# A change to a kernel

A Trainium2 kernel in raw Bass. Each change is traced through the code before it is run; then its result is given, and at the end why.

## The inputs

From the reference program:

~~~python
D_MODEL = 1024
BATCH = 1
SEQ = 512
DEPTH = 2
GRID_W = 64
CTX_LEN = 256
HEAD_DIM = 64
SCALE = HEAD_DIM ** -0.5
ROPE_HALF = HEAD_DIM // 2
ROPE_FREQS = HEAD_DIM // 4
ROPE_THETA = 10000.0
Q_BLOCK = 128
A_HEADS = 8
A_KV_HEADS = 2
B_HEADS = 8
B_KV_HEADS = 2
WINDOW = 128
C_HEADS = 8
NA_ROWS = 8
NA_COLS = 16
D_HEADS = 8
DECAY_LORA = 64
ICLR_LORA = 64
GATE_LORA = 128
GN_EPS = 64e-5
RMS_EPS = 1e-6
NEG_INF = -1e30
FFN_HIDDEN = -(-8 * D_MODEL // (3 * 256)) * 256
A_Q = A_HEADS * HEAD_DIM
A_KV = A_KV_HEADS * HEAD_DIM
B_Q = B_HEADS * HEAD_DIM
B_KV = B_KV_HEADS * HEAD_DIM
C_W = C_HEADS * HEAD_DIM
D_W = D_HEADS * HEAD_DIM
EVEN_WIDTHS = (A_Q, A_KV, A_KV, B_Q, B_KV, B_KV)
EVEN_IN = A_Q + 2 * A_KV + B_Q + 2 * B_KV
EVEN_MIX = A_Q + B_Q
D_SHIFT_W = 3 * D_W + DECAY_LORA + ICLR_LORA + GATE_LORA
ODD_IN = 3 * C_W + D_SHIFT_W
ODD_MIX = C_W + D_W
N_EVEN = (DEPTH + 1) // 2
N_ODD = DEPTH // 2
_first_inputs = first_inputs
_narrow_inputs = first_inputs
N_MOD = 6
def setup_inputs(seed=0):
    out = dict(first_inputs(seed))
    for name, value in second_inputs(seed + 1).items():
        if name != "x":
            out[name + "_2"] = value
    return out
def setup_inputs(seed=0):
    import zlib
    import numpy as np
    out = dict(_drawn_inputs(seed))
    spreads = {}
    factors = {'rpb_c': 3.354, 'ln_x_b': 2.758, 'norm_g_2': 3.632, 'ssd_conv_b_2': 7.589, 'ssd_d_2': 8.0}
    for name, (base, spread) in spreads.items():
        noise = np.random.default_rng([zlib.crc32(name.encode()), seed]).standard_normal(out[name].shape)
        drawn = base * np.exp(spread * noise) if base else spread * noise
        out[name] = jnp.asarray(drawn.astype(out[name].dtype))
    for name, factor in factors.items():
        out[name] = (out[name] * factor).astype(out[name].dtype)
    return out
~~~

## The kernel

This version passes the check below. Parts that the changes do not touch are left out, as marked.

~~~python
from contextlib import ExitStack, contextmanager
from dataclasses import dataclass
import numpy as np
import concourse.bass as bass
from concourse import mybir
F32 = mybir.dt.float32
F32R = mybir.dt.float32r
ALU = mybir.AluOpType
ACT = mybir.ActivationFunctionType
AX = mybir.AxisListType.X
P = 128
D = 1024
KD = D // P
CTX = 256
LAT = 512
TOK = CTX + LAT
FF = 2816
FT = FF // P
HD = 64
EPS = 1e-6
NEG = -1e30
# ... lines 22 to 24 left out
def stage(nc, *names):
    sems = [nc.alloc_semaphore(f"{n}_{nc.next_id()}") for n in names]
    with nc.Block() as block:
        yield (block, *sems)
    nc.clear_and_free_semaphores(sems)
    nc.all_engine_barrier()
def memory(nc, ctx):
    def sb(name, shape, dt=F32):
        return ctx.enter_context(nc.sbuf_tensor(f"{name}_{nc.next_id()}", shape, dt))
    def ps(name, shape):
        return ctx.enter_context(nc.psum_tensor(f"{name}_{nc.next_id()}", shape, F32))
# ... lines 36 to 95 left out
        return min(a for _, a, _, _ in self.streams)
    @property
    def lo(self):
        return min(t0 for _, _, t0, _ in self.streams)
# ... lines 100 to 143 left out
def stream(nc, xT, ones, lay, h, hidden, phases, norms, source=None, taps=None, mu=None):
# ... lines 145 to 149 left out
    W = TOK + (8 if conv else 4)
    Z0 = {0: 2, CTX: CTX + 6} if conv else {0: 1, CTX: CTX + 3}
    MARGIN = 4 if conv else 2
# ... lines 153 to 159 left out
    with ExitStack() as ctx:
        sb, ps = memory(nc, ctx)
# ... lines 162 to 165 left out
        square = [sb(f"square{j}", [P, TOK]) for j in range(2)]
        squares, rstd = sb("squares", [P, TOK]), sb("rstd", [P, TOK])
        eps = sb("eps", [P, 1])
# ... lines 169 to 179 left out
        with stage(nc, *names) as (block, *sems):
# ... lines 181 to 191 left out
            def _(sp):
                def load(p, i, s):
                    for j in range(2):
                        if not (p.g0 == 0 and is_step(i, 0)):
                            sp.wait_ge(S["w_ready"], 2 * i + (2 * p.g0 + j - 1))
                        sp.dma_start(staged[:, 0:p.KT, j * P:(j + 1) * P],
                                     p.w[:, :, bass.ds(i * p.stride + p.cols[j], P)]).then_inc(w_landed[j], 16)
                for p in phases:
                    steps_in(sp, p, lambda i, s: load(p, i, s))
# ... lines 201 to 342 left out
            def _(dve):
# ... lines 344 to 384 left out
                def finish(p, i, s):
# ... lines 386 to 417 left out
                    if USED[p.kind] == "in_used":
# ... lines 419 to 425 left out
                        for j in range(2):
                            if p.kind == "conv":
# ... lines 428 to 431 left out
                                tap, bias = taps
# ... lines 433 to 485 left out
            def _(pool):
# ... lines 487 to 496 left out
                def store(p, i, s):
                    for j in range(p.tiles):
                        rows = p.dram[bass.ds(i * (p.tiles * P) + (p.rows + j * P if p.kind == "store" else j * P), p.kept), :]
# ... lines 500 to 532 left out
def load_tokens(nc, xT, ident, parts):
    jobs = [(src, t, c0 + t) for src, c0 in parts for t in range(0, src.shape[0], P)]
    with ExitStack() as ctx:
        sb, ps = memory(nc, ctx)
        rows = [sb(f"rows{i}", [P, D]) for i in range(len(jobs))]
        turned = [ps(f"turned{i}", [P, 4, P]) for i in range(4)]
# ... lines 539 to 541 left out
            def _(sp):
                for i, (src, t, _) in enumerate(jobs):
                    sp.dma_start(rows[i][:], src[t:t + P, :]).then_inc(rows_ready, 16)
# ... lines 545 to 557 left out
            def _(dve):
                for i, (_, _, c) in enumerate(jobs):
                    for g in range(2):
                        n = 2 * i + g
                        dve.wait_ge(turned_ready, n + 1)
                        nc.vector.tensor_copy(xT[:, 4 * g:4 * g + 4, c:c + P], turned[n % 4][:]).then_inc(turned_used, 1)
def opening(nc, tables, ident, packs, conds, tokens, xT, w, b_cols, modT):
# ... lines 565 to 567 left out
    with ExitStack() as ctx:
        sb, ps = memory(nc, ctx)
# ... lines 570 to 572 left out
        turned = [ps(f"turned{i}", [P, 4, P]) for i in range(4)]
        small = [ps(f"small{i}", [P, P]) for i in range(2)]
        sums = ps("sums", [P, 2 * KD, 2])
# ... lines 576 to 578 left out
        with stage(nc, *names) as (block, *sems):
# ... lines 580 to 627 left out
            def _(act):
                act.wait_ge(S["cleared"], len(conds))
                act.wait_ge(S["vec_used"], 1)
                for i, cond in enumerate(conds):
                    for b in range(2):
                        op = nc.scalar.activation(cond[:, :, b], packs[0][0][:, KD * (2 * i + b):KD * (2 * i + b + 1)], ACT.Silu)
                    op.then_inc(S["cond_ready"], 1)
            @block.gpsimd
            def _(pool):
                for cond in conds:
                    nc.gpsimd.memset(cond[:], 0.0).then_inc(S["cleared"], 1)
                for v in range(1, len(packs)):
                    for r, n, src in packs[v][1]:
                        pool.dma_start(vectors[v][r:r + n, :], src).then_inc(S[f"vec_loaded{v}"], 16)
                for dst, src in tables[1:]:
                    pool.dma_start(dst[:], src).then_inc(S["tables_loaded"], 16)
            @block.vector
            def _(dve):
# ... lines 646 to 650 left out
                for s in range(n_mod):
# ... lines 652 to 654 left out
                    for i in AFTER[s]:
                        for g in range(2):
                            n, c = 2 * i + g, tokens[i][1]
                            dve.wait_ge(S["turned_ready"], n + 1)
                            nc.vector.tensor_copy(xT[:, 4 * g:4 * g + 4, c:c + P], turned[n % 4][:]).then_inc(S["turned_used"], 1)
                dve.wait_ge(S["summed"], 1)
# ... lines 661 to 663 left out
def modulation_columns(nc, ident, jobs):
    with ExitStack() as ctx:
        sb, ps = memory(nc, ctx)
        rows = [sb(f"rows{i}", [P, P]) for i in range(len(jobs))]
        turned = [ps(f"turned{i}", [P, P]) for i in range(len(jobs))]
        with stage(nc, "rows_loaded", "turned_ready") as (block, rows_loaded, turned_ready):
            @block.sync
            def _(sp):
                for i, (src, _, _, n0) in enumerate(jobs):
                    n = 6 * KD - n0
                    for b in range(2):
                        sp.dma_start(rows[i][b * n:(b + 1) * n, :], src[b, n0 * P:6 * D].rearrange("(n p) -> n p", p=P)
                                     ).then_inc(rows_loaded, 16)
            @block.tensor
            def _(pe):
                pe.wait_ge(rows_loaded, 32 * len(jobs))
                for i, (_, _, _, n0) in enumerate(jobs):
                    n = 2 * (6 * KD - n0)
                    nc.tensor.transpose(turned[i][:, 0:n], rows[i][0:n, :], ident[0:n, 0:n]).then_inc(turned_ready, 1)
            @block.vector
            def _(dve):
                for i, (_, b_cols, modT, n0) in enumerate(jobs):
                    n = 6 * KD - n0
                    dve.wait_ge(turned_ready, i + 1)
                    for b in range(2):
                        nc.vector.tensor_tensor(modT[:, n0:6 * KD, b], turned[i][:, b * n:(b + 1) * n], b_cols[:, n0:6 * KD], ALU.add)
def rms_scale(nc, xT, ones, gain):
    with ExitStack() as ctx:
        sb, ps = memory(nc, ctx)
        square = sb("square", [P, KD, LAT])
        rstd, std, eps = sb("rstd", [P, LAT]), sb("std", [P, LAT]), sb("eps", [P, 1])
        total = ps("total", [P, LAT])
        lat = slice(CTX, TOK)
        with stage(nc, "squared_even", "squared_odd", "eps_set", "summed", "std_ready", "rstd_ready") as (
                block, squared_even, squared_odd, eps_set, summed, std_ready, rstd_ready):
            @block.scalar
            def _(act):
                for k in range(0, KD, 2):
                    nc.scalar.activation(square[:, k, :], xT[:, k, lat], ACT.Square).then_inc(squared_even, 1)
                act.wait_ge(eps_set, 1)
                act.wait_ge(summed, 1)
                nc.scalar.activation(std[:], total[:], ACT.Sqrt, bias=eps[:, 0:1], scale=1.0 / D).then_inc(std_ready, 1)
            @block.tensor
            def _(pe):
                for k in range(KD):
                    pe.wait_ge(squared_odd if k % 2 else squared_even, k // 2 + 1)
                    mm = nc.tensor.matmul(total[:], ones[:], square[:, k, :], start=(k == 0), stop=(k == KD - 1))
                mm.then_inc(summed, 1)
            @block.vector
            def _(dve):
                nc.vector.memset(eps[:], EPS).then_inc(eps_set, 1)
                for k in range(1, KD, 2):
                    nc.vector.tensor_tensor(square[:, k, :], xT[:, k, lat], xT[:, k, lat], ALU.mult).then_inc(squared_odd, 1)
                dve.wait_ge(std_ready, 1)
                nc.vector.reciprocal(rstd[:], std[:]).then_inc(rstd_ready, 1)
                dve.wait_ge(rstd_ready, 1)
# ... lines 720 to 722 left out
def store_tokens(nc, xT, ident, out):
    with ExitStack() as ctx:
        sb, ps = memory(nc, ctx)
        rows = [sb(f"rows{i}", [P, D]) for i in range(LAT // P)]
        turned = [ps(f"turned{i}", [P, 4, P]) for i in range(4)]
        with stage(nc, "turned_ready", "turned_used", "stored") as (block, turned_ready, turned_used, stored):
            @block.tensor
            def _(pe):
                for n in range(2 * LAT // P):
                    if n >= 4:
                        pe.wait_ge(turned_used, n - 3)
                    c = CTX + n // 2 * P
                    for k in range(4):
                        tr = nc.tensor.transpose(turned[n % 4][:, k, :], xT[:, n % 2 * 4 + k, c:c + P], ident[:])
                    tr.then_inc(turned_ready, 1)
            @block.vector
            def _(dve):
                for n in range(2 * LAT // P):
                    dve.wait_ge(turned_ready, n + 1)
                    nc.vector.tensor_copy(rows[n // 2][:, n % 2 * 512:n % 2 * 512 + 512], turned[n % 4][:]
                                          ).then_inc(turned_used, 1)
            @block.sync
            def _(sp):
                for i in range(LAT // P):
# ... lines 747 to 844 stand in the diff
    q0: int
    pieces: tuple
    keys: tuple
    edges: tuple = ()
    biased: int = -1
    @property
    def width(self):
        return P * len(self.keys)
def whole_tile(i, biased=False):
# ... lines 854 to 866 left out
def attention(nc, ident, heads, qk, q_row, k_row, per_kv, v, v_row, mix, mix_row, tiles, edge=None, sinks=None, near=None, beside=None, tables=()):
# ... lines 868 to 874 left out
    with ExitStack() as ctx:
        sb, ps = memory(nc, ctx)
# ... lines 877 to 885 left out
        ntop, total, share = ([sb(f"{n}{s}", [P, 1]) for s in range(2)] for n in ("ntop", "total", "share"))
        bias = [sb(f"bias{s}", [P, 14, HD]) for s in range(2)] if near is not None else None
# ... lines 888 to 897 left out
        with stage(nc, "q_loaded0", "q_loaded1", "kv_loaded0", "kv_loaded1", "bias_loaded0", "bias_loaded1", "w_loaded0", "w_loaded1",
# ... lines 899 to 920 left out
            def _(sp):
                def load_kv(g):
# ... lines 923 to 928 left out
                    sp.dma_start(vT[s][:], v[v_row + g * HD:v_row + (g + 1) * HD, :]).then_inc(kv_loaded[s], 16)
                def load_q(h):
# ... lines 931 to 935 left out
                    if near is not None:
                        after(sp, adjusted, (h - 1) * per_head)
                        for r in range(2):
                            sp.dma_start(bias[s][HD * r:HD * r + HD, :, :], near[h, :, 1 - r:15 - r, :]).then_inc(bias_loaded[s], 16)
# ... lines 940 to 942 left out
                for h in range(heads):
                    if h == 0:
                        load_kv(0)
                        load_q(0)
                        for table, origin in tables:
                            sp.dma_start(table[:], origin).then_inc(tables_loaded, 16)
# ... lines 949 to 1041 left out
            def _(dve):
# ... lines 1043 to 1052 left out
                def top(n):
# ... lines 1054 to 1056 left out
                    if sinks is not None:
                        nc.vector.tensor_copy(b[:, t.width:t.width + 1], sinks[:, h:h + 1]).then_inc(adjusted, 1)
                    for c, side in t.edges:
                        nc.vector.tensor_tensor(b[:, c:c + P], b[:, c:c + P], edge[:, side, :], ALU.add).then_inc(adjusted, 1)
# ... lines 1061 to 1069 left out
                def scale(n):
                    p = n % 2
                    dve.wait_ge(exp_ready, n + 1)
                    nc.vector.reciprocal(share[p][:], total[p][:]).then_inc(share_ready, 1)
# ... lines 1074 to 1082 left out
                if tables:
                    dve.wait_ge(tables_loaded, 16 * len(tables))
# ... lines 1085 to 1100 left out
            def _(act):
                def cast_k(g):
# ... lines 1103 to 1105 left out
                    nc.scalar.copy(k_hi[s][:], k_raw[s][:]).then_inc(k_hi_ready, 1)
                def cast_q(h):
# ... lines 1108 to 1110 left out
                    nc.scalar.mul(q2[s][:, lo:TOK], q_raw[s][:, lo:TOK], HD ** -0.5).then_inc(q_hi, 1)
                def copy_v(g, part):
# ... lines 1113 to 1116 left out
                    nc.scalar.copy(vrow[g % 2][:, ks, :], aux[:, 0:(ks.stop - ks.start) * HD]).then_inc(v_ready, 1)
# ... lines 1118 to 1125 left out
                def copy_probs(n):
# ... lines 1127 to 1130 left out
                    into = ctx_T[s][:, :, t.q0:t.q0 + P] if t.q0 < CTX else None
# ... lines 1132 to 1137 left out
                    for c, k, m in runs:
                        dst = into if into is not None else lat_T[s][:, k:k + m, t.q0 - CTX:t.q0 - CTX + P]
                        op = nc.scalar.copy(dst, probsT_ps[:, c * P:(c + m) * P].rearrange("p (k q) -> p k q", q=P))
                    op.then_inc(probsT_copied, 1)
                def copy_out(h, m, t0, tn):
# ... lines 1143 to 1146 left out
                    nc.scalar.copy(outT[s][:, t0:t0 + tn], out_ps[0:HD, 0:tn]).then_inc(out_copied, 1)
                def finish(h, q):
                    if lat0 and q == 1:
                        copy_out(h, 0, 0, CTX)
                    if q == QT - (2 if lat0 else 1):
                        copy_out(h, 1 if lat0 else 0, CTX, LAT)
# ... lines 1153 to 1171 left out
            def _(pool):
# ... lines 1173 to 1177 left out
                def store_out(h):
                    pool.wait_ge(out_copied, (h + 1) * (2 if lat0 else 1))
                    pool.dma_start(mix[mix_row + h * HD:mix_row + (h + 1) * HD, lo:TOK], outT[h % 2][:, lo:TOK]).then_inc(stored[h % 2], 16)
                for h in range(heads):
                    if h:
                        if beside:
                            store_mod(h - 1)
                        store_out(h - 1)
                if beside:
                    store_mod(heads - 1)
                store_out(heads - 1)
                for s in range(2):
# ... lines 1190 to 1199 stand in the diff
RW = 512
CH = 64
NCH = TOK // CH
def rwkv_features(nc, mixed, w2, a2, g2, cols, block_ones, reset_table, arrays, dec, bonus, gate, beside):
    reset, reset_src = reset_table
    (kk_c, ka_c, rk_c, w0_c, a0_c) = cols
    TILES = RW // P
    RATE = float(np.exp(-0.5))
    UNITS = 4
    w_mod, cond, mod_rows, _ = beside
# ... lines 1210 to 1212 left out
    with ExitStack() as ctx:
        sb, ps = memory(nc, ctx)
# ... lines 1215 to 1227 left out
        parts = ((0, 512), (512, 256))
        with stage(nc, "lora_loaded", "lora_ready", "loaded0", "loaded1", "reset_loaded", "kk_in", "kk_squared", "kk_summed", "kk_root",
# ... lines 1230 to 1237 left out
            loaded, sums, exps, four = (loaded0, loaded1), (sums0, sums1), (exps0, exps1), (four0, four1)
# ... lines 1239 to 1246 left out
            def _(sp):
# ... lines 1248 to 1250 left out
                def load(m):
# ... lines 1252 to 1321 left out
            def _(act):
                def squares(m):
                    act.wait_ge(kk_in, m + 1)
                    after(act, kk_summed, m)
                    nc.scalar.activation(sq[:], kk[m % 2][:], ACT.Square).then_inc(kk_squared, 1)
                def root(m):
                    act.wait_ge(kk_summed, m + 1)
                    nc.scalar.activation(nrm[m % 2][:], Z[:, 0:TOK], ACT.Sqrt).then_inc(kk_root, 1)
# ... lines 1330 to 1416 left out
            def _(pool):
                def store(m, d):
                    pool.wait_ge(four[d], m + 1)
                    pool.wait_ge(exps[d], m + 1)
                    for n, t in enumerate((alpha[d], beta[d], kappa[d], rho[d])):
                        pool.dma_start(arrays[d, n, m * P:(m + 1) * P, :], t[:]).then_inc(stored[d], 16)
                    pool.dma_start(dec[d, m * P:(m + 1) * P, :], wc[d][:]).then_inc(stored[d], 16)
# ... lines 1424 to 1444 left out
def rwkv_chunks(nc, ident, masks_table, arrays, mixed, dec, ys):
# ... lines 1446 to 1449 left out
    with ExitStack() as ctx:
        sb, ps = memory(nc, ctx)
        slots = lambda n, shape: [[sb(f"{n}{s}{d}", shape) for d in range(2)] for s in range(2)]
        two = lambda n, shape: [sb(f"{n}{d}", shape) for d in range(2)]
        ar, be, ka = slots("ar", [P, H, 2, CH]), slots("be", [P, H, CH]), slots("ka", [P, H, CH])
# ... lines 1455 to 1469 left out
        with stage(nc, *names) as (block, *sems):
# ... lines 1471 to 1474 left out
            eye = masks[:, 0, 9, :]
# ... lines 1476 to 1496 left out
            def _(sp):
                def heads(t, cols):
                    return t.rearrange("(h k) t -> k h t", k=P)[:, :, cols]
                def load(i, s, latent):
# ... lines 1501 to 1773 left out
        sb, ps = memory(nc, ctx)
        y = [[sb(f"y{s}{n}", [P, LAT]) for n in range(4)] for s in range(2)]
        total, centred, square, std, out = ([sb(f"{n}{s}", [P, LAT]) for s in range(2)]
                                            for n in ("total", "centred", "square", "std", "out"))
        eps = sb("eps", [P, 1])
# ... lines 1779 to 1786 left out
            def _(sp):
                def load(i, s, first):
                    if not first:
                        sp.wait_ge(ready, i - 1)
                    for n, src in enumerate((ys[0], ys[1], bonus, gate)):
                        sp.dma_start(y[s][n][:], src[bass.ds(i * P, P), :]).then_inc(loaded[s], 16)
                steps_of(sp, TILES, load)
            @block.tensor
            def _(pe):
                def step(i, s, first):
                    pe.wait_ge(total_ready, i + 1)
                    nc.tensor.matmul(mean_ps[s][:], block_ones[:], total[s][:], start=True, stop=True).then_inc(mean_ready, 1)
                    pe.wait_ge(square_ready, i + 1)
                    nc.tensor.matmul(var_ps[s][:], block_ones[:], square[s][:], start=True, stop=True).then_inc(var_ready, 1)
                steps_of(pe, TILES, step)
            @block.scalar
            def _(act):
                act.wait_ge(eps_set, 1)
                def step(i, s, first):
                    act.wait_ge(centred_ready, i + 1)
                    nc.scalar.activation(square[s][:], centred[s][:], ACT.Square).then_inc(square_ready, 1)
                    act.wait_ge(var_ready, i + 1)
                    nc.scalar.activation(std[s][:], var_ps[s][:], ACT.Sqrt, bias=eps[:, 0:1], scale=1.0 / HD).then_inc(std_ready, 1)
                steps_of(act, TILES, step)
# ... lines 1811 to 1833 left out
            def _(pool):
                def store(i, s, first):
                    pool.wait_ge(ready, i + 1)
                    pool.dma_start(mix[bass.ds(i * P + row0, P), CTX:TOK], out[s][:]).then_inc(stored[s], 16)
                steps_of(pool, TILES, store)
                for s in range(2):
                    pool.wait_ge(stored[s], 16 * TILES // 2)
# ... lines 1841 to 1845 left out
    jobs = [(m, d) for m in range(2) for d in range(2)]
    with ExitStack() as ctx:
        sb, ps = memory(nc, ctx)
# ... lines 1849 to 1937 left out
            def _(pool):
                for i, (m, d) in enumerate(jobs):
                    pool.wait_ge(ready, i + 1)
                    for n in range(3):
                        pool.dma_start(arrays[d, n, m * P:(m + 1) * P, :], outs[n][:]).then_inc(stored, 16)
                    pool.dma_start(dec[d, m * P:(m + 1) * P, :], wc[:]).then_inc(stored, 16)
                pool.wait_ge(stored, 64 * len(jobs))
# ... lines 1945 to 1948 left out
        sb, ps = memory(nc, ctx)
# ... lines 1950 to 2076 left out
                def store(i, s, latent, first):
                    pool.wait_ge(o_c, 2 * i + 2)
                    for d in range(2):
                        pool.dma_start(ys[d].rearrange("(h v) t -> v h t", v=GV)[:, :, bass.ds(order(i, d, latent) * CH, CH)],
                                       o[s][d][:]).then_inc(stored[s], 16)
# ... lines 2082 to 2086 left out
        sb, ps = memory(nc, ctx)
        y0, y1, r, square, std, out = ([sb(f"{n}{s}", [P, TOK]) for s in range(2)] for n in ("y0", "y1", "r", "sq", "std", "out"))
        eps = sb("eps", [P, 1])
        total = [ps(f"total{s}", [P, 1024]) for s in range(2)]
# ... lines 2091 to 2096 left out
            def _(sp):
                def load(i, s, first):
                    if not first:
                        sp.wait_ge(ready, i - 1)
                    for dst, src in ((y0[s], ys[0][bass.ds(i * P, P), :]), (y1[s], ys[1][bass.ds(i * P, P), :]),
                                     (r[s], proj[bass.ds(i * P + AB_R, P), :])):
                        sp.dma_start(dst[:], src).then_inc(loaded[s], 16)
                steps_of(sp, GH, load)
            @block.tensor
            def _(pe):
                def step(i, s, first):
                    pe.wait_ge(squared, i + 1)
                    for t0, tn in ((0, 512), (512, 256)):
                        mm = nc.tensor.matmul(total[s][:, t0:t0 + tn], ones[:], square[s][:, t0:t0 + tn], start=True, stop=True)
                    mm.then_inc(summed, 1)
                steps_of(pe, GH, step)
# ... lines 2113 to 2140 left out
            def _(pool):
                def store(i, s, first):
                    pool.wait_ge(ready, i + 1)
                    pool.dma_start(mix[bass.ds(i * P, P), :], out[s][:]).then_inc(stored[s], 16)
                steps_of(pool, GH, store)
                for s in range(2):
                    pool.wait_ge(stored[s], 16 * GH // 2)
def gmlp(nc, ident, ones, proj, spatial_w, spatial_b, gain, mix):
    G = 4
    NT = TOK // P
    parts = ((0, 512), (512, 256))
    with ExitStack() as ctx:
        sb, ps = memory(nc, ctx)
        u, v = sb("u", [P, G, TOK]), sb("v", [P, G, TOK])
        square = sb("square", [P, G, TOK])
        mean, std, vt = sb("mean", [P, TOK]), sb("std", [P, TOK]), sb("vt", [P, NT, P])
        w, wt, bias = sb("w", [P, G, P]), sb("wt", [P, G, P]), sb("bias", [P, G, P])
        eps = sb("eps", [P, 1])
        sums = ps("sums", [P, 1024])
        turned = ps("turned", [P, 1024])
# ... lines 2161 to 2166 left out
            def _(sp):
                for dst, row in ((v, AB_G), (u, AB_U)):
                    sp.dma_start(dst[:], proj[row:row + G * P, :].rearrange("(g p) t -> p g t", p=P)).then_inc(loaded, 16)
                sp.dma_start(w[:], spatial_w.rearrange("g t s -> t g s")).then_inc(loaded, 16)
                sp.dma_start(bias[:], spatial_b.rearrange("(o g) t -> o g t", o=1).to_broadcast([P, G, P])).then_inc(loaded, 16)
# ... lines 2172 to 2246 left out
            def _(pool):
                pool.wait_ge(ready, G)
                pool.dma_start(mix[GVW:GVW + G * P, :].rearrange("(g p) t -> p g t", p=P), u[:]).then_inc(stored, 16)
                pool.wait_ge(stored, 16)
SI, SG, SH, SN = 2048, 4, 8, 128
GW = SI // SG
SC = 128
NSC = TOK // SC
SCC = CTX // SC
SSD_B, SSD_C, SSD_DT, SSD_Z = 2048, 2560, 3072, 3136
def ssd_steps(nc, ident, proj, dt_bias, a_log, reset_table, by_token, acum):
    reset, reset_src = reset_table
    R = 2 * SG * SH
    nac, eac, dtt, drt = by_token
    with ExitStack() as ctx:
        sb, ps = memory(nc, ctx)
        raw, mag, dt, da, c, e, rest = (sb(n, [R, TOK]) for n in ("raw", "mag", "dt", "da", "c", "e", "rest"))
        bias, a, one = sb("bias", [R, 1]), sb("a", [R, 1]), sb("one", [R, 1])
        turned = [ps(f"turned{n}", [P, NSC, R]) for n in range(3)]
# ... lines 2266 to 2315 left out
            def _(pe):
                pe.wait_ge(all_ready, 1)
                for n, src in enumerate((c, dt, rest)):
                    for k in range(NSC):
                        tr = nc.tensor.transpose(turned[n][:, k, :], src[:, k * SC:(k + 1) * SC], ident[0:R, 0:R])
                    tr.then_inc(turned_ready, 1)
def ssd_groups(nc, ident, mask_table, by_token, acum, xbc, skip_table, ys):
# ... lines 2323 to 2328 left out
    with ExitStack() as ctx:
        sb, ps = memory(nc, ctx)
# ... lines 2331 to 2342 left out
        with stage(nc, *names) as (block, *sems):
# ... lines 2344 to 2424 left out
            def _(act):
                def group(g, first):
# ... lines 2427 to 2444 left out
                    for w, (d, j, c) in enumerate(work):
                        s = w % 2
                        act.wait_ge(rows_loaded[s], g * (8 * NW) + 16 * (w // 2 + 1))
                        if j < NSC - 1:
                            if not (first and w < 2):
                                act.wait_ge(S["faded_c"], g * (NW - 2) + (w - 1))
                            edge = (SC - 1) * (1 - d)
                            nc.scalar.activation(last[d][:], rows[s][:, :, edge], ACT.Exp).then_inc(S["last_c"], 1)
                        if j >= SCC:
# ... lines 2454 to 2458 left out
                            for h in range(SH):
                                op = nc.scalar.activation(decay[d][:, h], shifted[d][:, h], ACT.Exp,
                                                          bias=nac[:, c, bass.ds(g * SH + (d * (SG * SH) + h), 1)])
# ... lines 2462 to 2465 left out
            def _(pool):
# ... lines 2467 to 2492 left out
                def store(g, m):
# ... lines 2494 to 2568 left out
def ssd_readout(nc, ident, ones, ys, proj, gain, out):
    T = GW // P
    with ExitStack() as ctx:
        sb, ps = memory(nc, ctx)
        y0, y1, z = ([sb(f"{n}{s}", [P, 4, 512]) for s in range(2)] for n in ("y0", "y1", "z"))
        scaled_rows = [sb(f"scaled_rows{s}", [P, T, LAT]) for s in range(2)]
        gated, square = sb("gated", [P, T, LAT]), sb("square", [P, T, LAT])
        std = [sb(f"std{s}", [P, LAT]) for s in range(2)]
        eps = sb("eps", [P, 1])
        turned = [ps(f"turned{t}", [P, LAT]) for t in range(T)]
        total = [ps(f"total{s}", [P, LAT]) for s in range(2)]
        def row_order(tile):
            return tile.rearrange("p (r c) -> p c r", c=64)
        with stage(nc, "eps_set", "loaded0", "loaded1", "sum_ready", "turned_ready", "silu_ready", "gated_ready", "squared",
# ... lines 2583 to 2636 left out
            def _(dve):
# ... lines 2638 to 2647 left out
                for g in range(SG):
# ... lines 2649 to 2660 left out
                    dve.wait_ge(std_ready, g + 1)
                    nc.vector.reciprocal(std[s][:], std[s][:]).then_inc(rstd_ready, 1)
                    dve.wait_ge(rstd_ready, g + 1)
                    dve.wait_ge(gated_ready, T * g + T)
                    if g >= 2:
                        dve.wait_ge(ready, g - 1)
# ... lines 2667 to 2679 left out
def build(nc, a, out):
    def dram(name, shape):
        return nc.dram_tensor(name, shape, F32, kind="Internal").ap()
    proj = dram("proj", (5184, TOK))
    mix = dram("mix", (D, TOK))
    rot = dram("rot", (1536, TOK))
# ... lines 2686 to 2695 left out
    with ExitStack() as ctx:
        sb, _ = memory(nc, ctx)
        xT = sb("xT", [P, KD, TOK])
        ident, ones, block_ones = sb("ident", [P, P]), sb("ones", [P, P]), sb("block_ones", [P, P])
# ... lines 2700 to 2711 left out
        norm_mix, norm_ffn, norm_out, norm_2, norm_out_2, qk_gains, mu = packed(
# ... lines 2713 to 2746 left out
        def stored(h, w, col0, ncols, lay, lat_only=False, **more):
# ... lines 2748 to 2770 left out
        def between(modT, gain, w_out, w_ffn, next_modT, next_gain, phases_of, by_column=False, **more):
            with ExitStack() as inner:
# ... lines 2773 to 2776 left out
                stream(nc, xT, ones, BOTH, h, hidden, phases + phases_of(h, 1),
                       [(modT, gain, SHIFT_FFN, SCALE_FFN, False), (next_modT, next_gain, SHIFT_MIX, SCALE_MIX, by_column)],
                       source=mix, **more)
        def last_of_block(modT, gain, w_out, w_ffn, final, hidden=None):
            with ExitStack() as inner:
                sb, _ = memory(nc, inner)
                h = Halves(sb, "h", [P, KD, ONLY_LAT.width])
                source = None if hidden else mix
                hidden = hidden or Halves(sb, "hidden", [P, KD, LAT])
                phases = out_phases(w_out, hidden, modT, ONLY_LAT, "x_ready" if source is not None else "")
                stream(nc, xT, ones, ONLY_LAT, h, hidden, phases + ffn_phases(h, hidden, *w_ffn, modT, ONLY_LAT),
                       [(modT, gain, SHIFT_FFN, SCALE_FFN, False)], source=source)
            rms_scale(nc, xT, ones, final)
# ... lines 2790 to 2798 stand in the diff
            attention(nc, ident, 8, proj, 0, 512, 1, proj, 1024, mix, 0, TILES_NEAR, near=a["neighbour_bias"], beside=products_of(second[0], 0))
            with ExitStack() as inner:
                sb, _ = memory(nc, inner)
                reset, masks = sb("reset", [P, TOK]), sb("masks", [P, 2, 10, CH])
                rwkv_features(nc, mixed, a["decay_w2"][0], a["iclr_a2"][0], a["gate_g2"][0], (kk, ka, rk, w0, a0), block_ones,
                              (reset, a["scan_reset"]), rwkv_arrays, rwkv_dec, bonus, gate, products_of(second[1], 0))
                rwkv_chunks(nc, ident, (masks, a["chunk_masks"]), rwkv_arrays, mixed, rwkv_dec, rwkv_ys)
                rwkv_readout(nc, rwkv_ys, block_ones, ln_w, ln_b, bonus, gate, mix, RW)
        def gla_layer():
            with ExitStack() as inner:
                sb, _ = memory(nc, inner)
                reset, masks = sb("reset", [P, TOK]), sb("masks", [P, 2, 10, CH])
                gla_features(nc, proj, a["ab_gate_w_2"][0], gate_b, (reset, a["scan_reset"]), gla_arrays, gla_dec)
                gla_chunks(nc, ident, (masks, a["chunk_masks"]), gla_arrays, proj, gla_dec, gla_ys)
                gla_readout(nc, gla_ys, ones, gla_gain, proj, mix)
# ... lines 2814 to 2823 left out
        cond, first = conditions(a["w_mod"], b_first, "first")
# ... lines 2825 to 2849 left out
def rope_tables():
# ... lines 2851 to 2853 left out
    cos, sin = np.ones((P, TOK), np.float32), np.zeros((P, TOK), np.float32)
# ... lines 2855 to 2858 left out
def window_edges():
    q, k = np.arange(P)[:, None], np.arange(P)[None]
    return np.ascontiguousarray(np.stack([np.where(k >= q, 0, NEG), np.where(k <= q, 0, NEG)], 1).astype(np.float32))
def neighbour_bias(rpb):
# ... lines 2863 to 2866 left out
    table = np.where(inside[None, None], rpb[:, :, column], np.asarray(NEG, rpb.dtype))
    return np.ascontiguousarray(table.transpose(0, 2, 1, 3))
def chunk_masks():
# ... lines 2870 to 2872 left out
        before, pos = (j < t, t) if d == 0 else (j > t, 63 - t)
# ... lines 2874 to 2878 left out
    return np.concatenate([out, out])
def scan_reset():
    m = np.ones((P, TOK), np.float32)
    m[:, ::64] = 0
    return m
def scan_reset_ssd():
    m = np.ones((P, TOK), np.float32)
    m[:, ::128] = 0
    return m
def ssd_mask():
    s, l = np.arange(128)[:, None], np.arange(128)[None]
    out = np.zeros((128, 2, 128), np.float32)
    out[:, 0], out[:, 1] = np.where(s <= l, 0, NEG), np.where(s >= l, 0, NEG)
    return out
def tables():
# ... lines 2894 to 2900 stand in the diff
    import concourse.bacc as bacc
    from concourse.bass_utils import run_bass_kernel_spmd
    arrays = {n: np.ascontiguousarray(v) for n, v in inputs.items()}
    rpb = arrays.pop("rpb_c")
    arrays["neighbour_bias"] = neighbour_bias(rpb[0])
    q, k = arrays.pop("q_norm_a")[0], arrays.pop("k_norm_a")[0]
    swap = lambda g: np.concatenate([g[32:], g[:32]])
    arrays["qk_gains"] = np.concatenate([g for turn in (lambda g: g, swap) for g in [turn(q)] * 8 + [turn(k)] * 2])
    arrays.update(tables())
    nc = bacc.Bacc("TRN2", target_bir_lowering=False, num_devices=1)
    aps = {n: nc.dram_tensor(f"in_{n}", v.shape, mybir.dt.from_np(v.dtype), kind="ExternalInput").ap()
# ... lines 2912 to 2916 left out
~~~

## The check

Each version is built for the chip and then run in the instruction-level simulator with its race detector on. The run must end, and the outputs must be finite and agree with the reference within bounds. A version can fail by a data race, a semaphore race, a deadlock, NaN or inf, wrong values, a read of memory that it has not written, or a refusal by the build. The simulator fills memory that was never written with NaN and refuses most reads of bytes that still belong to an earlier tile.

## Change 1, to the kernel above

~~~diff
--- before.py
+++ after.py
@@ -747,98 +747,143 @@
                     sp.wait_ge(turned_used, 2 * i + 2)
                     sp.dma_start(out[i * P:(i + 1) * P, :], rows[i][:]).then_inc(stored, 16)
                 sp.wait_ge(stored, 16 * LAT // P)
-def rope(nc, src, dst, row0, tiles, consts, gains=None, tables=()):
-    block_ones, cos, sin = consts
+def rope(nc, ident, src, dst, jobs, block_ones, swap_table, gains, cos_table, sin_table):
+    (swap, swap_src), (cos, cos_src), (sin, sin_src) = swap_table, cos_table, sin_table
+    SLOTS = 3
+    TT = TOK // P
+    normed = [n for n, (_, g) in enumerate(jobs) if g >= 0]
     with ExitStack() as ctx:
         sb, ps = memory(nc, ctx)
-        plain = [sb(f"plain{s}", [P, TOK]) for s in range(2)]
-        swapped = [sb(f"swapped{s}", [P, TOK]) for s in range(2)]
-        square = [sb(f"square{s}", [P, TOK]) for s in range(2)]
-        std = [sb(f"std{s}", [P, TOK]) for s in range(2)]
-        rstd = [sb(f"rstd{s}", [P, TOK]) for s in range(2)]
-        turned = [sb(f"turned{s}", [P, TOK]) for s in range(2)]
-        other = [sb(f"other{s}", [P, TOK]) for s in range(2)]
+        plain, turned = ([sb(f"{n}{s}", [P, TOK]) for s in range(SLOTS)] for n in ("plain", "turned"))
+        other, square = sb("other", [P, TOK]), sb("square", [P, TOK])
+        std, rstd = sb("std", [P, TT, 2]), sb("rstd", [P, TT, 2])
+        spread = sb("spread", [P, TT, 2, HD])
         eps = sb("eps", [P, 1])
-        total = [ps(f"total{s}", [P, 1024]) for s in range(2)]
-        with stage(nc, "loaded0", "loaded1", "eps_set", "squared", "summed", "std_ready", "rstd_ready", "parts",
-                   "joined", "ready", "stored0", "stored1", "tables_loaded") as (
-                block, loaded0, loaded1, eps_set, squared, summed, std_ready, rstd_ready, parts, joined, ready,
-                stored0, stored1, tables_loaded):
-            loaded, stored = (loaded0, loaded1), (stored0, stored1)
+        swapped = [ps(f"swapped{s}", [P, 1024]) for s in range(2)]
+        scale = ps("scale", [P, 1024])
+        sums = ps("sums", [P, TT, 2])
+        names = ["tables_loaded"] + [f"loaded{s}" for s in range(SLOTS)] + [f"stored{s}" for s in range(SLOTS)] + [
+            "eps_set", "swap_ready", "parts", "joined", "squared", "summed", "std_ready", "rstd_ready", "spread_ready", "scale_ready", "ready"]
+        with stage(nc, *names) as (block, *sems):
+            S = dict(zip(names, sems))
+            loaded, stored = ([S[f"{n}{s}"] for s in range(SLOTS)] for n in ("loaded", "stored"))
+            def done_with(n):
+                return sum(1 for m in normed if m <= n)
             @block.sync
             def _(sp):
-                for table, origin in tables:
-                    sp.dma_start(table[:], origin).then_inc(tables_loaded, 16)
-                def load(i, s, first):
-                    if not first:
-                        sp.wait_ge(ready, i - 1)
-                    sp.dma_start(plain[s][:], src[bass.ds(i * P + row0, P), :]).then_inc(loaded[s], 16)
-                    for h in range(4):
-                        sp.dma_start(swapped[s][32 * h:32 * h + 32, :],
-                                     src[bass.ds(i * P + (row0 + 32 * (h ^ 1)), 32), :]).then_inc(loaded[s], 16)
-                steps_of(sp, tiles, load)
+                for n, (row, _) in enumerate(jobs):
+                    if n >= SLOTS:
+                        sp.wait_ge(S["parts"], 2 * (n - SLOTS) + 1)
+                        sp.wait_ge(S["swap_ready"], n - SLOTS + 1)
+                        if done_with(n - SLOTS):
+                            sp.wait_ge(S["squared"], done_with(n - SLOTS))
+                    sp.dma_start(plain[n % SLOTS][:], src[row:row + P, :]).then_inc(loaded[n % SLOTS], 16)
+                    if n == 0:
+                        for table, origin in ((swap, swap_src), (cos, cos_src), (sin, sin_src)):
+                            sp.dma_start(table[:], origin).then_inc(S["tables_loaded"], 16)
+            @block.tensor
+            def _(pe):
+                def swap_halves(n):
+                    pe.wait_ge(loaded[n % SLOTS], 16 * (n // SLOTS + 1))
+                    if n >= 2:
+                        pe.wait_ge(S["parts"], 2 * (n - 2) + 2)
+                    for t0, tn in ((0, 512), (512, 256)):
+                        mm = nc.tensor.matmul(swapped[n % 2][:, t0:t0 + tn], swap[:], plain[n % SLOTS][:, t0:t0 + tn], start=True, stop=True)
+                    mm.then_inc(S["swap_ready"], 1)
+                def sum_squares(i):
+                    pe.wait_ge(S["squared"], i + 1)
+                    if i:
+                        pe.wait_ge(S["std_ready"], i)
+                    for t in range(TT):
+                        mm = nc.tensor.matmul(sums[:, t, :], square[:, t * P:(t + 1) * P], block_ones[:].rearrange("p (h c) -> p c h", h=2)[:, 0, :],
+                                              start=True, stop=True)
+                    mm.then_inc(S["summed"], 1)
+                def widen(i):
+                    pe.wait_ge(S["spread_ready"], i + 1)
+                    if i:
+                        pe.wait_ge(S["ready"], normed[i - 1] + 1)
+                    for t in range(TT):
+                        mm = nc.tensor.matmul(scale[:, t * P:(t + 1) * P], spread[:, t, :, :].rearrange("p h c -> p (h c)"), ident[:],
+                                              start=True, stop=True)
+                    mm.then_inc(S["scale_ready"], 1)
+                pe.wait_ge(S["tables_loaded"], 48)
+                for n, (_, g) in enumerate(jobs):
+                    swap_halves(n)
+                    if g >= 0:
+                        sum_squares(normed.index(n))
+                    if n and jobs[n - 1][1] >= 0:
+                        widen(normed.index(n - 1))
+                if jobs[-1][1] >= 0:
+                    widen(len(normed) - 1)
+            @block.scalar
+            def _(act):
+                act.wait_ge(S["eps_set"], 1)
+                for i, n in enumerate(normed):
+                    act.wait_ge(loaded[n % SLOTS], 16 * (n // SLOTS + 1))
+                    if i:
+                        act.wait_ge(S["summed"], i)
+                    nc.scalar.activation(square[:], plain[n % SLOTS][:], ACT.Square).then_inc(S["squared"], 1)
+                    act.wait_ge(S["summed"], i + 1)
+                    if i:
+                        act.wait_ge(S["rstd_ready"], i)
+                    nc.scalar.activation(std[:], sums[:], ACT.Sqrt, bias=eps[:, 0:1], scale=1.0 / HD).then_inc(S["std_ready"], 1)
+                    act.wait_ge(S["rstd_ready"], i + 1)
+                    if i:
+                        act.wait_ge(S["scale_ready"], i)
+                    nc.scalar.copy(spread[:], rstd[:].rearrange("p t (h o) -> p t h o", o=1).to_broadcast([P, TT, 2, HD])
+                                   ).then_inc(S["spread_ready"], 1)
+            @block.vector
+            def _(dve):
+                def invert(n):
+                    i = normed.index(n)
+                    dve.wait_ge(S["std_ready"], i + 1)
+                    if i:
+                        dve.wait_ge(S["spread_ready"], i)
+                    nc.vector.reciprocal(rstd[:], std[:]).then_inc(S["rstd_ready"], 1)
+                def rotate(n):
+                    s, g = n % SLOTS, jobs[n][1]
+                    dve.wait_ge(loaded[s], 16 * (n // SLOTS + 1))
+                    if n >= SLOTS:
+                        dve.wait_ge(stored[s], 16 * (n // SLOTS))
+                    if n:
+                        dve.wait_ge(S["joined"], n)
+                    for j, (t, table, into) in enumerate(((plain[s][:], cos, turned[s]), (swapped[n % 2][:, 0:TOK], sin, other))):
+                        if j:
+                            dve.wait_ge(S["swap_ready"], n + 1)
+                        if g >= 0:
+                            op = nc.vector.scalar_tensor_tensor(out=into[:], in0=t, scalar=gains[:, g:g + 1, j], in1=table[:],
+                                                                op0=ALU.mult, op1=ALU.mult)
+                        else:
+                            op = nc.vector.tensor_tensor(into[:], t, table[:], ALU.mult)
+                        op.then_inc(S["parts"], 1)
+                    if g >= 0:
+                        invert(n)
+                    dve.wait_ge(S["parts"], 2 * n + 2)
+                    op = nc.vector.tensor_tensor(turned[s][:], turned[s][:], other[:], ALU.add)
+                    op.then_inc(S["joined"], 1)
+                    if g < 0:
+                        dve.wait_ge(S["joined"], n + 1)
+                def finish(n):
+                    if jobs[n][1] >= 0:
+                        dve.wait_ge(S["scale_ready"], normed.index(n) + 1)
+                        dve.wait_ge(S["joined"], n + 1)
+                        nc.vector.tensor_tensor(turned[n % SLOTS][:], turned[n % SLOTS][:], scale[:, 0:TOK], ALU.mult).then_inc(S["ready"], 1)
+                    else:
+                        dve.sem_inc(S["ready"], 1)
+                nc.vector.memset(eps[:], EPS).then_inc(S["eps_set"], 1)
+                dve.wait_ge(S["tables_loaded"], 48)
+                for n in range(len(jobs)):
+                    rotate(n)
+                    if n:
+                        finish(n - 1)
+                finish(len(jobs) - 1)
             @block.gpsimd
             def _(pool):
-                nc.gpsimd.memset(eps[:], EPS).then_inc(eps_set, 1)
-            @block.scalar
-            def _(act):
-                def norm(i, s, first):
-                    act.wait_ge(loaded[s], 80 if first else (i - s) * 40 + 80)
-                    if not first:
-                        act.wait_ge(summed, i - 1)
-                    nc.scalar.activation(square[s][:], plain[s][:], ACT.Square).then_inc(squared, 1)
-                    act.wait_ge(summed, i + 1)
-                    nc.scalar.activation(std[s][:], total[s][:, 0:TOK], ACT.Sqrt, bias=eps[:, 0:1], scale=1.0 / HD
-                                         ).then_inc(std_ready, 1)
-                if gains is not None:
-                    act.wait_ge(eps_set, 1)
-                    steps_of(act, tiles, norm)
-            @block.tensor
-            def _(pe):
-                def norm(i, s, first):
-                    pe.wait_ge(squared, i + 1)
-                    if not first:
-                        pe.wait_ge(std_ready, i - 1)
-                    for t0, tn in ((0, 512), (512, 256)):
-                        mm = nc.tensor.matmul(total[s][:, t0:t0 + tn], block_ones[:], square[s][:, t0:t0 + tn],
-                                              start=True, stop=True)
-                    mm.then_inc(summed, 1)
-                if gains is not None:
-                    steps_of(pe, tiles, norm)
-            @block.vector
-            def _(dve):
-                def rotate(i, s, first):
-                    dve.wait_ge(loaded[s], 80 if first else (i - s) * 40 + 80)
-                    if not first:
-                        dve.wait_ge(stored[s], (i - s) * 8)
-                    for n, (t, table, into) in enumerate(((plain[s], cos, turned[s]), (swapped[s], sin, other[s]))):
-                        if gains is not None:
-                            op = nc.vector.scalar_tensor_tensor(out=into[:], in0=t[:], scalar=gains[:, bass.ds(i, 1), n],
-                                                                in1=table[:], op0=ALU.mult, op1=ALU.mult)
-                        else:
-                            op = nc.vector.tensor_tensor(into[:], t[:], table[:], ALU.mult)
-                        op.then_inc(parts, 1)
-                    dve.wait_ge(parts, 2 * i + 2)
-                    op = nc.vector.tensor_tensor(turned[s][:], turned[s][:], other[s][:], ALU.add)
-                    if gains is not None:
-                        op.then_inc(joined, 1)
-                        dve.wait_ge(std_ready, i + 1)
-                        nc.vector.reciprocal(rstd[s][:], std[s][:]).then_inc(rstd_ready, 1)
-                        dve.wait_ge(joined, i + 1)
-                        dve.wait_ge(rstd_ready, i + 1)
-                        op = nc.vector.tensor_tensor(turned[s][:], turned[s][:], rstd[s][:], ALU.mult)
-                    op.then_inc(ready, 1)
-                if tables:
-                    dve.wait_ge(tables_loaded, 16 * len(tables))
-                steps_of(dve, tiles, rotate)
-            @block.gpsimd
-            def _(pool):
-                def store(i, s, first):
-                    pool.wait_ge(ready, i + 1)
-                    pool.dma_start(dst[bass.ds(i * P + row0, P), :], turned[s][:]).then_inc(stored[s], 16)
-                steps_of(pool, tiles, store)
-                for s in range(2):
-                    pool.wait_ge(stored[s], 16 * ((tiles + 1 - s) // 2))
+                for n, (row, _) in enumerate(jobs):
+                    pool.wait_ge(S["ready"], n + 1)
+                    pool.dma_start(dst[row:row + P, :], turned[n % SLOTS][:]).then_inc(stored[n % SLOTS], 16)
+                for s in range(SLOTS):
+                    pool.wait_ge(stored[s], 16 * len(range(s, len(jobs), SLOTS)))
 MOD_GROUPS = 4
 @dataclass
 class QueryTile:
@@ -1190,10 +1235,8 @@
                     pool.wait_ge(stored[s], 8 * heads)
                     if beside:
                         pool.wait_ge(mod_stored[s], 8 * MOD_GROUPS * heads)
-def even_mixer(nc, ident, proj, rot, mix, block_ones, gains, cos, sin, edge, sinks, beside=(None, None)):
-    consts = (block_ones, cos[0], sin[0])
-    rope(nc, proj, rot, 0, 5, consts, gains, tables=(cos, sin))
-    rope(nc, proj, rot, 768, 5, consts)
+def even_mixer(nc, ident, proj, rot, mix, block_ones, swap, gains, cos, sin, edge, sinks, beside=(None, None)):
+    rope(nc, ident, proj, rot, [job for m in range(5) for job in ((m * P, m), (768 + m * P, -1))], block_ones, swap, gains, cos, sin)
     attention(nc, ident, 8, rot, 0, 512, 4, proj, 640, mix, 0, TILES_WHOLE, beside=beside[0])
     attention(nc, ident, 8, rot, 768, 1280, 4, proj, 1408, mix, 512, TILES_WINDOW, edge=edge[0], sinks=sinks[0], beside=beside[1],
               tables=(edge, sinks))
@@ -2790,9 +2833,9 @@
         def attention_layer():
             with ExitStack() as inner:
                 sb, _ = memory(nc, inner)
-                cos, sin = sb("cos", [P, TOK]), sb("sin", [P, TOK])
+                cos, sin, swap = sb("cos", [P, TOK]), sb("sin", [P, TOK]), sb("swap", [P, P])
                 edge, sinks = sb("edge", [P, 2, P]), sb("sinks", [P, 8])
-                even_mixer(nc, ident, proj, rot, mix, block_ones, qk_gains.rearrange("p (n t) -> p t n", n=2),
+                even_mixer(nc, ident, proj, rot, mix, block_ones, (swap, a["half_swap"]), qk_gains.rearrange("p (n t) -> p t n", n=2),
                            (cos, a["rope_cos"]), (sin, a["rope_sin"]), (edge, a["window_edges"]), (sinks, on_lanes(a["sink_b"][0], 8)),
                            beside=(products_of(first[0], 2 * KD), products_of(first[1], 0)))
         def rwkv_layer():
@@ -2894,7 +2937,7 @@
     cos, sin = rope_tables()
     return {"identity": np.eye(P, dtype=np.float32), "all_ones": np.ones((P, P), np.float32),
             "block_ones": np.kron(np.eye(2), np.ones((HD, HD))).astype(np.float32),
-            "rope_cos": cos, "rope_sin": sin, "window_edges": window_edges(),
+            "half_swap": np.eye(P, dtype=np.float32)[np.arange(P) ^ 32], "rope_cos": cos, "rope_sin": sin, "window_edges": window_edges(),
             "scan_reset": scan_reset(), "scan_reset_ssd": scan_reset_ssd(),
             "chunk_masks": chunk_masks(), "ssd_mask": ssd_mask()}
 def kernel(**inputs):
~~~

### Trace

1. Hunks in order.
 - `rope` is rewritten. Three `plain`/`turned` slots; single `other`, `square`, `std`, `rstd`, `spread`. PSUM holds `swapped0/1` (2 banks each), `scale` (2) and `sums` (48 bytes). The half swap becomes a matmul with `swap`, the root is taken on `[P, 6, 2]`, and `spread` against `ident` turns it back. New semaphores: `swap_ready`, `spread_ready`, `scale_ready`, `loaded2` and `stored2`. `ready` is now raised by `tensor_tensor` and by `dve.sem_inc`.
 - `even_mixer` makes one `rope` call with ten jobs: (0,0), (768,-1), (128,1), (896,-1), ..., (512,4), (1280,-1).
 - `attention_layer` adds the `swap` tile `[P, P]`.
 - `tables` adds `half_swap`.

2. Names and shapes. `half_swap` enters `arrays` through `arrays.update(tables())`, so `a["half_swap"]` should exist. It is symmetric with row p at p^32, which matches the old `32 * (h ^ 1)`. `swap`, `cos` and `sin` are loaded at n = 0; PE and DVE both wait `tables_loaded` 48, the full count. PSUM takes 4 + 2 + 1 banks of 8, and SBUF shrinks.

3. Layouts. In `sum_squares` the stationary operand is `square[:, t*P:(t+1)*P]` (K = channel, M = token) and the moving one is columns 0 and 64 of `block_ones`, so `sums[token, t, h]` is the head's sum. Six `start=True` matmuls share a bank: could one destroy another? The Trainium skill's PSUM page says the flag clears bits over the bank, not data, and nothing here accumulates. `widen` gives out[channel, token] = spread[token, channel]; each piece is 128 columns within one bank. Scaling after rotation is valid because both halves share a head. `gains[:, g:g + 1, j]` is `[P, 1]`.

4. Loads. Job 3 reuses slot 0 after `parts` >= 1 (DVE has read `plain`), `swap_ready` >= 1 and `squared` >= 1. Job 5 reuses slot 2 after `parts` >= 5, `swap_ready` >= 3, `squared` >= 2. Job 9 (slot 0, job 6) waits 13, 7, 4. All readers are covered, and one load per slot is in flight.

5. Reuse of single buffers. `swapped[n % 2]`: PE waits `parts` 2(n-2)+2. `sums`: PE waits `std_ready` i. `square`: ACT waits `summed` i. `std`: ACT waits `rstd_ready` i. `rstd`: DVE waits `spread_ready` i. `spread`: ACT waits `scale_ready` i. `other`: DVE waits `joined` n before rotating. `turned[s]`: `stored[s]` 16*(n//3). `scale`: PE waits `ready` >= `normed[i-1] + 1`, that is 1, 3, 5, 7. `eps`: the DVE memset is awaited by ACT through `eps_set`.

6. Is there a cycle? DVE `rotate(0)` needs swap 0, then `std_ready` 1, which comes from PE at n = 0. PE at n = 1 does swap 1, then `widen(0)` on ACT's spread, fed by `invert(0)`. DVE `rotate(1)` then `finish(0)` needs `scale_ready` 1, available. `rotate(3)` needs store 0, released by `finish(0)`; `rotate(4)` needs store 1, released by `finish(1)` after `rotate(2)`. At i = 4 PE's `widen(4)` follows swap 9 and waits `ready` 7, raised by `finish(6)` after `rotate(7)`. No cycle.

7. Now `ready`. For a normed job the increment rides on the `tensor_tensor`; for the others it is `dve.sem_inc(S["ready"], 1)`. The Trainium skill's PSUM page states that semaphore ops execute on the sequencer, which waits only for earlier instructions to be dispatched, not finished. Can `sem_inc` overtake a multiply?
 - First trips: `rotate(1)`, `finish(0)` (multiply), `rotate(2)`, `finish(1)` (`sem_inc`). Between them `rotate(2)` does `dve.wait_ge(S["parts"], 6)`, met by operations queued behind the multiply. VectorE is strict FIFO, so the multiply is done. Its own data is settled by `rotate(1)`'s `dve.wait_ge(S["joined"], 2)`.
 - Middle: `finish(4)` multiply, then `rotate(6)` waits `parts` 14, then `finish(5)`. Closed in the same way.
 - Last: `rotate(9)` waits `parts` 20 and `joined` 10. Then `finish(8)` waits `scale_ready` 5 and `joined` 9, both before the multiply, and issues the multiply on `turned[2]`. The loop ends and `finish(9)` runs immediately. Job 9 has g = -1, so it does only `dve.sem_inc(S["ready"], 1)`. No wait stands between them.

8. Following that tail: `ready` is 8 before it, since the waits in `rotate(9)` follow `finish(7)`. The multiply covers 768 fp32 columns, while `sem_inc` needs only dispatch. So 8 to 9 can come from job 9's `sem_inc`. On Pool, `pool.wait_ge(S["ready"], 9)` for n = 8 can be met by either increment. If `sem_inc` meets it, the DMA reads `turned[2]` while the multiply rewrites it, and rows 512..639 of `rot` may go out unscaled. `wait_ge(ready, 10)` for job 9 needs both and is sound.

9. Final drain: `stored` targets 64, 48, 48 match jobs per slot 4, 3, 3. `rot` rows written are the same ten tiles as before.

10. Weighing. Loads, buffer reuse, banks and layouts close. The one open place is the tail, where two unordered increments of `ready` compete for the wait at 9. The competing increments are the first fault, and the unordered read of `turned[2]` follows from them. The forecast is a semaphore race, with a data race on `turned[2]` as the alternative report. A pass remains possible if the simulator holds `sem_inc` until earlier VectorE work completes.

Verdict before the run: it fails with a semaphore race (chance of passing: 27 in 100).

### Result

The version failed with a semaphore race.

~~~text
SemaphoreRace: Pool (I-1835) waits for semaphore $117 ready_1495 >= 9, which can be met by DVE (I-1814) (incremented it to 9) and also by DVE (I-1815) (incremented it to 10): on hardware the wait may pass after either.
~~~

## Trying a fix

Steps 7 and 8 found it: I-1814 is the multiply of `finish(8)`, I-1815 the `sem_inc` of `finish(9)`, and the wait at 9 is Pool's for job 8. The repair tried here puts the multiply's completion before the `sem_inc`; a wait in `finish` covers every plain job.

~~~diff
--- before.py
+++ after.py
@@ -870,4 +870,5 @@
                         nc.vector.tensor_tensor(turned[n % SLOTS][:], turned[n % SLOTS][:], scale[:, 0:TOK], ALU.mult).then_inc(S["ready"], 1)
                     else:
+                        dve.wait_ge(S["ready"], n)
                         dve.sem_inc(S["ready"], 1)
                 nc.vector.memset(eps[:], EPS).then_inc(S["eps_set"], 1)
~~~

Jobs 0 to n - 1 raise `ready` exactly n times, so `finish(9)` now waits for 9, which only the multiply of `finish(8)` can supply. The increment to 10 is then ordered after the one Pool counts, and the store of `turned[2]` follows the finished multiply. VectorE issued that multiply earlier, so the wait cannot deadlock. The first fault may have hidden a later one in the left-out code, but the printed waits of `rope` close. Chance of passing: 90 in 100.

The patched version passed the check.

The pass confirms the named cause and shows that the added wait orders the last `sem_inc`; the patched version was not run on a chip. It cures the fault. In earlier trips the wait is redundant, because a `parts` wait already covers the multiply, and at the tail no VectorE work of `rope` follows it. The printed lines of `rope` show no other place to mend.

## Why change 1 failed

The rule that the race message applies: a wait for at least a count must not be open to an increment that it does not count and that is ordered neither behind that wait nor behind the increments it counts. The Trainium skill's PSUM page adds that dispatch of an earlier engine instruction is not its completion. Before the change, each `ready` increment rode on the tile's last VectorE operation. A chip would be exposed: the DMA could store unscaled rows (not run).

The trace in hindsight. The right cause was reached. Steps 7 and 8 decided it and hold. One link in step 6 is wrong: `std_ready` is raised by ACT's `Sqrt` activation, after PE raises `summed`, not by PE; its finding of no cycle still stands. The result settles the doubt in step 10 that the simulator might hold `sem_inc` behind VectorE work: the checker does not count it as ordered.

To carry over. When one semaphore counts both engine completions and bare `sem_inc` steps, check the last loop trip and what runs after the loop especially: a wait that separated the two in every earlier trip may be absent there.
